# A change to a kernel

A Trainium2 kernel in raw Bass. Each change is traced through the code before it is run; then its result is given, and at the end why.

## The inputs

From the reference program:

~~~python
D_MODEL = 1024
BATCH = 1
SEQ = 512
DEPTH = 2
N_A_LAYERS = DEPTH // 2
N_B_LAYERS = DEPTH - N_A_LAYERS
D_FF = ((8 * D_MODEL // 3 + 255) // 256) * 256
N_FFN_PER_LAYER = 2
POOL_WINDOWS = (2, 4, 8, 16)
POOL_GROUPS = len(POOL_WINDOWS)
POOL_GROUP_DIM = D_MODEL // POOL_GROUPS
ATTN_GROUPS = ((128, 1), (512, 4), (2048, 16))
N_ATTN_GROUPS = len(ATTN_GROUPS)
HEAD_DIM = 64
HEADS_PER_GROUP = D_MODEL // (2 * HEAD_DIM)
QKV_WIDTH = N_ATTN_GROUPS * HEADS_PER_GROUP * HEAD_DIM
O_WIDTH = HEADS_PER_GROUP * HEAD_DIM
ROPE_THETA = 10000.0
N_NORMS_PER_LAYER = 6
RMS_EPS = 1e-6
NEG_BIG = -1e30
CTX_LEN = 256
GRID_W = 64
N_MIXERS = 4
GROUP_W = D_MODEL // N_MIXERS
D_MIX = GROUP_W * N_MIXERS
HG_DK = 64
HG_DV = 64
HG_HEADS = GROUP_W // HG_DV
HG_CHUNK = 64
GA_HEADS = GROUP_W // HEAD_DIM
GA_KV = GA_HEADS // 2
DF_V = 64
DF_QK = DF_V // 2
DF_HEADS = GROUP_W // DF_V
WN_HEADS = GROUP_W // HEAD_DIM
WN_KV = WN_HEADS // 2
WINDOW = 128
Q_BLOCK = 128
LN_EPS = 1e-5
def setup_inputs(seed=0):
    out = dict(first_inputs(seed))
    for name, value in second_inputs(seed + 1).items():
        if name != "x":
            out[name + "_2"] = value
    return out
def setup_inputs(seed=0):
    import zlib
    import numpy as np
    out = dict(_drawn_inputs(seed))
    spreads = {}
    factors = {'ctx_2': 8.0,
     'c_ctx_2': 4.564,
     'b_ada_2': 7.286,
     'hg_lb_logits_2': 8.0,
     'hg_norm_g_2': 8.0,
     'ga_q_norm_g_2': 8.0,
     'ga_k_norm_g_2': 8.0,
     'df_lambda_2': 8.0,
     'df_subln_g_2': 8.0,
     'wn_sink_2': 8.0}
    for name, (base, spread) in spreads.items():
        noise = np.random.default_rng([zlib.crc32(name.encode()), seed]).standard_normal(out[name].shape)
        drawn = base * np.exp(spread * noise) if base else spread * noise
        out[name] = __import__('jax').numpy.asarray(drawn.astype(out[name].dtype))
    for name, factor in factors.items():
        out[name] = (out[name] * factor).astype(out[name].dtype)
    return out
~~~

## The kernel

This version passes the check below. Parts that the changes do not touch are left out, as marked.

~~~python
import math
from contextlib import ExitStack, nullcontext
import numpy as np
import concourse.bass as bass
from concourse import mybir
from concourse.alu_op_type import AluOpType as ALU
F32 = mybir.dt.float32
F32R = mybir.dt.float32r
BF16 = mybir.dt.bfloat16
I32 = mybir.dt.int32
ACT = mybir.ActivationFunctionType
AX = mybir.AxisListType
P = 128
D = 1024
KC = D // P
# ... lines 16 to 36 left out
FOUR = 4 * P
# ... lines 38 to 62 left out
def constants():
# ... lines 64 to 69 left out
    for d in range(P):
        first = (d // 32) % 2 == 0
        m[d + 32 if first else d - 32, d] = -1.0 if first else 1.0
# ... lines 73 to 77 left out
    for h in (16, 8):
# ... lines 79 to 83 left out
        first = ((p // h) % 2 == 0)[:, None]
        c[f"cos{h}"], c[f"sin{h}"] = np.cos(ang), np.where(first, -1.0, 1.0) * np.sin(ang)
# ... lines 86 to 100 left out
        (s >> (l + 1) == tt >> (l + 1)) & ((s >> l) % 2 == 0) & ((tt >> l) % 2 == 1) for l in range(NLOW - 1)]
    back = [s == tt] + [
        (s >> (l + 1) == tt >> (l + 1)) & ((s >> l) % 2 == 1) & ((tt >> l) % 2 == 0) for l in range(NLOW - 1)]
    levels = np.stack([np.stack(low, 1), np.stack(back, 1)], 1).reshape(P, -1).astype(np.float32)
# ... lines 105 to 113 stand in the diff
V_AT = (0, 0, 1, 0, 1, 1)
def tile_plan():
    plan = []
    def ffn(layer, i):
        f0 = 0
        for part in FF_PARTS:
            for j in range(part):
                plan.append(("cols", "ffn_w_gate", (layer, i), (f0 + j) * P))
                plan.append(("cols", "ffn_w_up", (layer, i), (f0 + j) * P))
            for m in range(KC):
                plan.append(("down", (layer, i), f0, part, m))
                if (layer, i) in ADA_FFNS and part != FF_PARTS[-1]:
                    n = sum(t[0] == "ada" for t in plan)
                    plan.append(("ada", n // 4, n % 4))
            f0 += part
    def pool():
        plan.extend(("cols", "pool_w_in", (0,), m * P) for m in range(KC))
        plan.extend(("group", g) for g in (0, 2))
        plan.extend(("cols", "pool_w_out", (0,), m * P) for m in range(KC))
    def attention():
        for hp in range(A_HEADS // 2):
            for g in range(3):
                plan.append(("cols", "attn_w_q", (0,), (g * 4 + hp) * P))
                plan.append(("cols", "w_k", (), (g * 4 + hp) * P))
                plan.append(("cols", "w_v", (), (g * 4 + hp) * P))
        plan.extend(("attn_o", m) for m in range(0, KC, 2))
    def mixers(layer):
        w = lambda c: plan.append(("cols", "w_in_2", (layer,), c * P))
        heads = lambda base, hp: plan.append(("heads", layer, base * P, hp))
# ... lines 143 to 145 left out
        for what, a in ATTEND_TILES:
            kind, hp = ATTENDS[a]
            if kind == "diff":
                w(dict(q=12, k=14, v=16, g=26)[what] + hp)
            elif what in "kv":
                w(dict(k=10, v=11)[what] + (10 if kind == "window" else 0))
            else:
                heads((8 if kind == "global" else 18) if what == "q" else (24 if kind == "global" else 28), hp)
        plan.extend(("mix_o", layer, m) for m in range(KC))
# ... lines 155 to 160 left out
    for layer in range(DEPTH):
# ... lines 162 to 165 left out
LOADED = [n for n, ada in enumerate(IS_ADA) if not ada]
NS = len(LOADED)
def even_runs(first, blocks):
    at = lambda b: [LOADED[first + 4 * b + j] for j in range(4)]
    b = 0
    while b < blocks:
        e, step = b + 1, None
        while e < blocks:
            d = {y - x for x, y in zip(at(e - 1), at(e))}
            if d not in ({4}, {8}) or (step is not None and d != {step}):
                break
            step = min(d)
            e += 1
        yield b, e - b, step or 4
# ... lines 180 to 182 left out
def lay_out_tiles(a):
    out = np.zeros((NT, P, KC, P), np.float32)
    for n, t in enumerate(tile_plan()):
        if t[0] == "cols":
            w = a[t[1]][t[2]][:, t[3]:t[3] + P]
        elif t[0] == "down":
            w = a["ffn_w_down"][t[1]][t[2] * P:(t[2] + t[3]) * P, t[4] * P:(t[4] + 1) * P]
        elif t[0] == "ada":
            layer, at = divmod(t[1] * FOUR, 3 * D)
            w = a["w_ada_2"][layer][t[2] * 2 * P:(t[2] + 1) * 2 * P, at:at + FOUR].reshape(2, P, 4, P).transpose(0, 2, 1, 3)
        elif t[0] == "heads":
            w = a["w_in_2"][t[1]][:, t[2]:t[2] + 2 * P].reshape(D, 4, HEAD)[:, [t[3], t[3] + 2]].reshape(D, P)
        elif t[0] == "mix_o":
            w = a["w_out_2"][t[1]][:, t[2] * P:(t[2] + 1) * P].reshape(4, 4, HEAD, P)
            w = np.stack([w[0], w[1][[0, 2, 1, 3]], w[2], w[3][[0, 2, 1, 3]]])
        elif t[0] == "group":
# ... lines 199 to 217 left out
def dilated_units():
    units = []
    for i in range(LQ):
        for h in range(2):
# ... lines 222 to 224 left out
            units.append((i, h, blocks))
    return units
def score_units(a, layer):
    kind, units = ATTENDS[a][0], []
    nq = NQ if layer < DEPTH - 1 else LQ
    heads = 2 if kind == "diff" else 1
    count = 2 * heads
    def unit(tiles, masks, h, of_ctx):
        if kind == "diff":
            lanes = [(HEAD * h + HEAD // 2 * m, HEAD // 2) for m in range(2)]
        else:
            lanes = [(HEAD * h_, HEAD) for h_ in range(2)]
        i = tiles[0][0]
        at = (i if not of_ctx or i >= LQ else nq + i) * count
        units.append(dict(tiles=tiles, masks=masks, lanes=lanes, n=tiles[0][3], h=2 * h, at=at, of_ctx=of_ctx, below=(nq + i) * count))
    for i in range(0, nq, 2):
        for h in range(heads):
            unit([(i + t, t * CTX, SEQ, CTX) for t in range(2)], [], h, True)
        for t in range(i, min(i + 2, LQ)):
            lo, hi = (max(t - 1, 0), min(t + 2, LQ)) if kind == "window" else (0, LQ)
            masks = [((j - lo) * P, "wprev" if j < t else "wnext") for j in range(lo, hi) if j != t and kind == "window"]
            for h in range(heads):
                unit([(t, 0, lo * P, (hi - lo) * P)], masks, h, False)
    return units
def value_groups(a, layer):
    kind, groups = ATTENDS[a][0], []
    for j in (LQ, LQ + 1):
        groups.append(dict(j=j, q0=0, n=SEQ, masks=[]))
    for j in range(LQ):
        lo, hi = (max(j - 1, 0), min(j + 2, LQ)) if kind == "window" else (0, LQ)
        masks = [((i - lo) * P, "wnext" if i > j else "wprev") for i in range(lo, hi) if i != j and kind == "window"]
        groups.append(dict(j=j, q0=lo * P, n=(hi - lo) * P, masks=masks))
    if layer < DEPTH - 1:
        for j in (LQ, LQ + 1):
            groups.append(dict(j=j, q0=SEQ, n=CTX, masks=[]))
    w = HEAD // 2 if kind == "diff" else HEAD
    out = [dict(g, m=m, lanes=[(HEAD * h + at, w, h) for h in range(2)]) for g in groups for m, at in enumerate(range(0, HEAD, w))]
    for i, g in enumerate(out):
        mine = [k for k, o in enumerate(out) if (o["q0"] == SEQ) == (g["q0"] == SEQ)]
# ... lines 264 to 340 stand in the diff
        self.n = {}
    def take(self, name, k=1):
        at = self.n.get(name, 0)
        self.n[name] = at + k
        return at
    def at(self, name):
        return self.n.get(name, 0)
# ... lines 348 to 352 left out
def build(nc, wts, par, con, tab, masks, levels, pos, x, ctx_in, out, scratch, stop=None):
    ctx = ExitStack()
    with ctx:
# ... lines 356 to 385 left out
        def mask(name):
            return mk[:, MASKS.index(name) * P:(MASKS.index(name) + 1) * P]
# ... lines 388 to 414 left out
        taken = sem("taken")
# ... lines 416 to 436 left out
        fv_ready, v_ready, aux_full, aux_done = sem("fv_ready"), sem("v_ready"), sem("aux_full"), sem("aux_done")
# ... lines 438 to 451 left out
        for layer in range(DEPTH):
            PHASES += [("ada", layer), ("scan", layer, 0), ("scan", layer, 1), ("attend", layer), ("mix", layer)]
        PHASES = PHASES[:stop]
        H_TOTAL = KC * (1 + sum(p[0] in ("ffn", "pool", "dilated", "mix") for p in PHASES))
# ... lines 456 to 464 left out
        LAST = len(ATTENDS) - 1
# ... lines 466 to 469 left out
        def fill_bank(fill):
            return 2 if fill in PROLOGUE and PROLOGUE.index(fill) % 2 else 4
        def lanes_of(a):
            return 4 if ATTENDS[a][0] == "diff" else 2
        def of_unit(v, a, u, at=None):
# ... lines 475 to 543 left out
        def halves(v, l):
# ... lines 545 to 558 left out
        def x_parts(layer=None):
# ... lines 560 to 594 left out
        def _(pool):
# ... lines 596 to 630 left out
            def low_parts(parts, ready):
                for src, hi, lo in parts:
                    pool.wait_ge(part_hi, c.take("part") + 1)
# ... lines 634 to 647 left out
        def _(act):
# ... lines 649 to 672 left out
            def loop_tiles(n0, blocks, after):
                for b, times, step in even_runs(n0 + 2, blocks):
                    with turns(act, times) as i:
                        for j in range(4):
# ... lines 677 to 679 left out
                            act.wait_ge(raw_in[at % RAW], i * (16 * step // RAW) + 16 * (at // RAW + 1))
# ... lines 681 to 700 left out
            def high_parts(parts):
                for src, hi, lo in parts:
                    act.wait_ge(part_ready, c.take("part") + 1)
                    act.activation(hi, src, ACT.Copy).then_inc(part_hi, 1)
            def h_squares():
                base = c.at("h")
# ... lines 707 to 711 left out
            def ffn(layer, i):
                h_squares()
                for part in FF_PARTS:
                    def silu(i, n, j):
                        if j % 2 == 0:
                            act.wait_ge(taken, i * 4 + (n + 1))
# ... lines 718 to 720 left out
                    if part != FF_PARTS[-1]:
                        tiles_loop(KC)
                exp_ln_tables()
                for m in range(KC):
                    tile()
                    if m:
                        act.wait_ge(taken, c.at("tile") - 1 + 4)
                        square(fo[:, m - 1, :])
                act.wait_ge(taken, c.at("tile") + 4)
# ... lines 730 to 743 left out
            def attend_dilated(scale):
                units = attention()
                q, k, v, p, pt, o = buffers()
                u0, g0 = c.at("unit"), c.at("group")
                ends = []
                for u in units:
                    ends.append(g0 + len(groups(u)) + (ends[-1] - g0 if ends else 0))
                def evacuate(i):
                    for b, blocks in enumerate(groups(units[i])):
# ... lines 753 to 760 left out
                for i, u in enumerate(units):
                    n = len(u["blocks"]) * P
                    act.wait_ge(neg_ready, u0 + i + 1)
                    if i >= len(p):
                        act.wait_ge(pt_full, ends[i - len(p)])
# ... lines 766 to 769 left out
                evacuate(len(units) - 1)
                c.take("unit", len(units))
            def dilated():
# ... lines 773 to 789 left out
                norm(taken, lambda k: n - 4 + k // 2 + 1 + 4, lambda k: fo[:, k, :])
# ... lines 791 to 802 left out
            def decays(s, t, way, layer):
# ... lines 804 to 808 left out
                last = t * P + (P - 1 if way == 0 else 0)
                act.activation(qi[s % 3], b, ACT.Exp)
                ins = act.activation(kd[s % 2], b, ACT.Exp, scale=-1.0, bias=sz[:, last:last + 1])
# ... lines 812 to 824 left out
            def scan(layer, hp):
                for j, what in enumerate("qgfif"):
                    n = tile()
                    if what in "qg":
                        v = (sq_q if what == "q" else sg)[:, 0:tokens(what, layer)]
                        act.wait_ge(taken, n + 1 + 4)
# ... lines 831 to 834 left out
                for way in range(2):
# ... lines 836 to 841 left out
                    for i in range(-1, NQ):
                        if i + 1 < NQ:
                            decays(s0 + i + 1, tiles_[i + 1], way, layer)
                        if i >= 0 and has_output(tiles_[i], layer):
# ... lines 846 to 849 left out
                            for rows, cols, l in far_products(way):
                                ins = act.activation(far[n % 2][rows, :, cols], ps[rows, 6:8, cols.start:cols.stop], ACT.Copy)
# ... lines 852 to 858 left out
            def head_rstd_of(fill, n_tok):
                act.wait_ge(aux_full, c.take("aux") + 1)
                b = banks(fill_bank(fill), n_tok)
                own(act.activation(b, b, ACT.Ln, bias=eps_c, scale=1.0 / HEAD))
                act.activation(b, b, ACT.Exp, scale=-0.5).then_inc(head_rstd, 1)
            def gate_silu(n_tok):
                act.wait_ge(gate_in, c.take("gate") + 1)
# ... lines 866 to 873 stand in the diff
                    n_tok = tokens(what, layer)
                    if what == "g":
                        gate_silu(n_tok)
                    elif ATTENDS[a][0] == "global" and what in "kq":
                        head_square(a, what, n_tok)
                def finish(fill):
                    what, a = fill
                    if what == "v":
                        c.take("aux")
                    elif ATTENDS[a][0] == "global" and what in "kq":
                        head_rstd_of(fill, tokens(what, layer))
                def exps(a, i):
                    u, scale = score_units(a, layer)[i], scale_of(ATTENDS[a][0])
                    act.wait_ge(negm_ready, c.take("scores") + 1)
                    m, d = of_unit(negm, a, u), of_unit(den2, a, u)
                    for t, (_, col_, _, n) in enumerate(u["tiles"]):
# ... lines 890 to 893 left out
                def rows(a):
                    n_i, n_l = out_tiles(layer), lanes_of(a)
                    act.wait_ge(scores_done, c.at("scores"))
                    if ATTENDS[a][0] == "window":
                        sunk = slice(LQ * n_l, (n_i + LQ) * n_l)
                        act.activation(esink[:, sunk], esink[:, sunk], ACT.Exp)
                    act.wait_ge(shrink_in, c.take("rows") + 1)
                    act.activation(shrink[:, 0:LQ * n_l], shrink[:, 0:LQ * n_l], ACT.Exp).then_inc(shrunk, 1)
                    act.wait_ge(den_given, c.at("rows"))
# ... lines 903 to 905 left out
                def weights(a, i):
                    g, scale = value_groups(a, layer)[i], scale_of(ATTENDS[a][0])
# ... lines 908 to 914 left out
                def end(a):
                    if ATTENDS[a][0] != "diff":
                        return
                    n_q = out_tiles(layer) * P
                    act.wait_ge(v_used, c.at("item"))
                    act.activation(osq[:, 0:n_q], banks(0, n_q), ACT.Square).then_inc(osq_ready, 1)
                    act.wait_ge(orms_full, c.take("orms") + 1)
# ... lines 922 to 928 stand in the diff
            def mix(layer):
                for m in range(KC):
                    tile()
                for k in range(KC):
# ... lines 933 to 951 left out
            run = dict(ffn=ffn, pool=pool, keep=keep, dilated=dilated, ada=ada_phase, scan=scan, attend=attend_phase, mix=mix)
# ... lines 953 to 955 left out
        def _(pe):
# ... lines 957 to 963 left out
            def mm3(outs, s, k, hi, lo, cols, start, stop):
                for w, x_, first, last in ((wh, hi, start, False), (wh, lo, False, False), (wl, hi, False, stop)):
                    for out_, at in zip(outs, cols):
                        ins = pe.matmul(out_, w[:, s, k * P:(k + 1) * P], x_(k, at), start=first, stop=last)
                return ins
            def settle():
                if c.at("tile"):
                    pe.wait_ge(taken, c.at("tile") + 4)
            def tiles_loop(n0, times, kn, hi, lo):
                with pe.Fori(0, times) as i:
                    for j in range(4):
                        pe.wait_ge(lo_done, i * 4 + (n0 + j + 1))
                        pe.wait_ge(taken, i * 4 + (n0 + j + 1))
# ... lines 977 to 979 left out
            def chunks(k, kn, hi, lo):
                tiles_loop(c.take("tile", k // 4 * 4), k // 4, kn, hi, lo)
                for j in range(k % 4):
                    n = tile()
                    pe.wait_ge(taken, n + 1)
# ... lines 985 to 991 left out
            def pair():
                n = tile()
                pe.wait_ge(taken, n + 3)
                return n, [2 * (n % 2), 2 * (n % 2) + 1]
            def down_and_ada(part):
                n0, g0 = c.take("tile", KC), c.take("ada group", KC // 4)
                with pe.Fori(0, KC // 4) as i:
                    for j in range(4):
                        n, at = n0 + j, LOADED[n0 + j] + 1
                        pe.wait_ge(lo_done, i * 4 + (n + 1))
                        pe.wait_ge(taken, i * 4 + (n + 1))
                        for k in range(part):
                            ins = mm3([ps[:, n % 4, 0:SEQ]], n % SPLIT, k, a_hi, a_lo, [0], k == 0, k == part - 1)
# ... lines 1005 to 1034 left out
            def first_two(tiles):
                n0, x0 = c.take("tile", 2), c.take("x", KC)
                pe.wait_ge(lo_done, n0 + 2)
                for k in range(KC):
                    pe.wait_ge(x_ready, x0 + k + 1)
                    for j, (bb, rr) in enumerate(tiles):
# ... lines 1041 to 1049 left out
            def ffn(layer, i):
# ... lines 1051 to 1053 left out
                for number, part in enumerate(FF_PARTS):
                    chunks(2 * part - (2 if number == 0 else 0), KC, x_hi, x_lo)
                    wait_a(part)
                    if part != FF_PARTS[-1]:
                        if has_ada(layer, i):
                            down_and_ada(part)
                        else:
                            chunks(KC, part, a_hi, a_lo)
                for m in range(KC):
                    n = tile()
                    pe.wait_ge(taken, n + 1)
                    for k in range(part):
                        ins = mm3([ps[:, n % 4, :]], n % SPLIT, k, a_hi, a_lo, [0], k == 0, k == part - 1)
# ... lines 1067 to 1092 left out
            def settle_but_this(n):
                pe.wait_ge(taken, n + 4)
            def attend_dilated():
                units = attention()
# ... lines 1097 to 1099 left out
                def scores(i):
                    u = units[i]
                    if i >= 2:
                        pe.wait_ge(p_ready, u0 + i - 1)
                    if i >= 1 and over(u) and over(units[i - 1]):
                        pe.wait_ge(p_ready, u0 + i)
                    for b, n in key_runs(i, u):
                        g, j, _ = u["blocks"][b]
                        masked = [a for a in range(b, b + n) if u["blocks"][a][2] is not None]
                        out_ = slot(i, u)[:, b * P:(b + n) * P]
                        ins = pe.matmul(out_, q(u, g), k(u, g, j, n), start=True, stop=not masked, skip_group_check=True)
                        for a in masked:
                            ins = pe.matmul(slot(i, u)[:, a * P:(a + 1) * P], mask("ident"), mask(u["blocks"][a][2]),
                                            start=False, stop=a == masked[-1], skip_group_check=True)
                    ins.then_inc(s_full, 1)
                def transposes(i):
                    u = units[i]
                    pe.wait_ge(p_ready, u0 + i + 1)
                    for b, blocks in enumerate(groups(u)):
# ... lines 1119 to 1124 left out
                        evacuated.append((name, c.at(name)))
                        for a, blk in enumerate(blocks):
                            ins = pe.transpose(ps[:, g % 2, a * P:(a + 1) * P], p[i % len(p)][:, blk * P:(blk + 1) * P], ident)
                        ins.then_inc(pt_full, 1)
                def values(i, last_group):
                    u = units[i]
# ... lines 1131 to 1135 left out
                    for b, (g, j, m) in enumerate(u["blocks"]):
                        ins = pe.matmul(o_psum, pt[i % 2][:, b * P:(b + 1) * P], v(u, g, j), start=b == 0, stop=b == n - 1)
                    ins.then_inc(o_full, 1)
                scores(0)
                ends = []
                for i in range(len(units)):
                    if i + 1 < len(units):
                        scores(i + 1)
                    transposes(i)
                    ends.append(len(evacuated))
                    if i >= 1:
                        values(i - 1, ends[i - 1])
                values(len(units) - 1, ends[-1])
                c.take("unit", len(units))
# ... lines 1150 to 1159 left out
            def dilated():
# ... lines 1161 to 1164 left out
                for hp in range(A_HEADS // 2):
                    settle()
                    for g in range(3):
                        for what in range(3):
                            n = tile()
                            pe.wait_ge(taken, n + 1)
# ... lines 1171 to 1176 left out
                            if what:
                                pe.wait_ge(taken, n + 4)
# ... lines 1179 to 1186 left out
                for m in range(0, KC, 2):
                    n, bb = pair()
                    for b in range(2):
                        for k in range(4):
                            blk = b * 4 + k
                            for w, x_, first, last in ((wh, ah, k == 0, False), (wh, al, False, False), (wl, ah, False, k == 3)):
                                ins = pe.matmul(ps[:, bb[b], :], w[:, n % SPLIT, blk * P:(blk + 1) * P],
                                                x_[:, (KC + k) * SEQ:(KC + k + 1) * SEQ], start=first, stop=last)
# ... lines 1195 to 1205 left out
            def products(s, t, way, full):
                pe.wait_ge(ops_ready, s + 1)
                if full:
# ... lines 1209 to 1223 left out
                    for h in range(2):
                        r = slice(HEAD * h, HEAD * (h + 1))
                        for rows, cols, l in far_products(way):
                            ins = pe.matmul(ps[rows, 6 + h, cols], level(s, l)[r, rows], level(s, l)[r, cols], start=True, stop=True)
# ... lines 1228 to 1231 left out
            def step(s, t, full):
# ... lines 1233 to 1245 left out
            def scan(layer, hp):
                if hp == 0:
                    settle()
                    n = c.at("tile")
                    first_two([([2 * ((n + j) % 2), 2 * ((n + j) % 2) + 1], runs(tokens(what, layer))) for j, what in enumerate("qg")])
                for j, what in enumerate("qgfif"):
# ... lines 1252 to 1256 left out
                for way in range(2):
# ... lines 1258 to 1260 left out
                    for i in range(-1, NQ):
                        if i + 1 < NQ:
                            products(s0 + i + 1, tiles_[i + 1], way, has_output(tiles_[i + 1], layer))
                        if i >= 0:
                            step(s0 + i, tiles_[i], has_output(tiles_[i], layer))
                get(d2p, "d2p")
                turn_outputs(so, out_tiles(layer), 6)
            def add_mask(lanes, name, last):
                for out_ in lanes:
# ... lines 1270 to 1284 stand in the diff
                    what, a = fill
                    at = fill_bank(fill) * 512
                    if what == "v":
                        pe.wait_ge(fv_ready, c.take("fv") + 1)
                        for i in range(NQ):
                            ins = pe.transpose(flat[:, at + i * P:at + (i + 1) * P], fv2[:, i * P:(i + 1) * P], ident)
                        c.take("aux")
                        ins.then_inc(aux_full, 1)
                    elif ATTENDS[a][0] == "global" and what in "kq":
# ... lines 1294 to 1296 left out
                        c.take("aux")
                        ins.then_inc(aux_full, 1)
                def scores(a, i):
                    (qh, ql), (kh, kl) = parts_of(Q_AT[a]), parts_of(K_AT[a])
                    u = score_units(a, layer)[i]
                    if i == 0:
                        c.take("parts", len(FIRST_TILES[a]))
                        pe.wait_ge(parts_ready, c.at("parts"))
                        pe.wait_ge(lrow_ready, c.at("rows"))
                        pe.wait_ge(o_free, c.at("ended"))
                        if a == 0:
                            pe.wait_ge(exp_done, c.at("item"))
                    pe.wait_ge(scores_done, c.take("scores"))
                    for q_tile, col_, tok, n in u["tiles"]:
                        for number, (x_, y_) in enumerate(((qh, kh), (qh, kl), (ql, kh))):
                            for lane, (r0, w) in enumerate(u["lanes"]):
                                ins = pe.matmul(ps[:, 6 + lane, col_:col_ + n], x_[r0:r0 + w, q_tile * P:(q_tile + 1) * P], y_[r0:r0 + w, tok:tok + n],
                                                start=number == 0 and col_ == 0, stop=number == 2 and not u["masks"], skip_group_check=True)
                    for number, (col_, name) in enumerate(u["masks"]):
                        ins = add_mask([ps[:, 6 + lane, col_:col_ + P] for lane in range(2)], name, number == len(u["masks"]) - 1)
                    ins.then_inc(scores_full, 1)
                def rows(a):
                    pe.wait_ge(lcol_ready, c.take("rows") + 1)
                    for i in range(out_tiles(layer)):
                        ins = pe.transpose(flat[:, 6 * 512 + i * P:6 * 512 + (i + 1) * P], lcol[:, i * P:(i + 1) * P], ident)
                    ins.then_inc(lt_full, 1)
                def weights(a, i):
                    (qh, ql), (kh, kl) = parts_of(Q_AT[a]), parts_of(K_AT[a])
# ... lines 1325 to 1335 stand in the diff
                    outs = [ps[:, weight_bank(a, i, lane), 0:g["n"]] for lane in range(2)]
                    q = slice(g["q0"], g["q0"] + g["n"])
                    key = slice(g["j"] * P, (g["j"] + 1) * P)
                    for number, (x_, y_) in enumerate(((kh, qh), (kl, qh), (kh, ql), (None, None))):
                        for lane, (r0, w, h) in enumerate(g["lanes"]):
                            r = slice(r0, r0 + w)
                            stat, mov = (ones_r[r, :], lrow[r, q]) if x_ is None else (x_[r, key], y_[r, q])
                            ins = pe.matmul(outs[lane], stat, mov, start=number == 0, stop=number == 3 and not g["masks"], skip_group_check=True)
                            if number == 3 and not g["masks"]:
                                ins.then_inc(st_full, 1)
                    for number, (at_, name) in enumerate(g["masks"]):
                        ins = add_mask([o_[:, at_:at_ + P] for o_ in outs], name, number == len(g["masks"]) - 1)
                    if g["masks"]:
                        ins.then_inc(st_full, 2)
                def values(a, i):
# ... lines 1351 to 1356 stand in the diff
                        vv = (nlv if g["m"] else v2)[V_AT[a]][:, g["j"] * P + HEAD * h:g["j"] * P + HEAD * (h + 1)]
                        pe.matmul(flat[HEAD * h:HEAD * (h + 1), g["q0"]:g["q0"] + g["n"]], vv, pring[t % len(pring)][:, 0:g["n"]],
                                  start=g["first"], stop=g["last"], skip_group_check=True).then_inc(v_used, 1)
                def end(a):
                    c.take("ended")
                    if ATTENDS[a][0] == "diff":
                        pe.wait_ge(osq_ready, c.take("osq") + 1)
                        pe.wait_ge(lrow_ready, c.at("rows"))
                        for b, (at_, w) in enumerate(runs(out_tiles(layer) * P)):
# ... lines 1366 to 1372 stand in the diff
            def mix(layer):
                wait_a(KC)
                settle()
                n_tok = out_tiles(layer) * P
# ... lines 1377 to 1380 left out
                for k in range(KC):
                    get(d2p, "d2p")
                    for b, (at, w) in enumerate(runs(n_tok)):
                        ins = pe.matmul(ps[:, 4 + b, 0:w], ones, hc[:, k, at:at + w], start=k == 0, stop=k == KC - 1)
                give(ins, p2d, "p2d")
                for k in range(KC):
                    get(a2p, "a2p")
                    for b, (at, w) in enumerate(runs(n_tok)):
# ... lines 1389 to 1392 left out
            run = dict(ffn=ffn, pool=pool, keep=lambda: None, dilated=dilated, ada=lambda layer: None, scan=scan, attend=attend_phase, mix=mix)
# ... lines 1394 to 1396 left out
        def _(dve):
# ... lines 1398 to 1416 left out
            def took(ins, n):
                ins.then_inc(taken, 1)
                dve.wait_ge(taken, n + 5)
# ... lines 1420 to 1426 left out
            def to_parts(parts, ready, name, form):
                x0 = c.take(name, KC)
                for k, (t, hi, lo) in enumerate(parts):
# ... lines 1430 to 1445 left out
            def down_loop(first, with_ada=False):
                n0 = c.take("tile", KC)
                with dve.Fori(0, KC // 4) as i:
                    for j in range(4):
# ... lines 1450 to 1453 left out
                        if first:
                            dve.tensor_copy(dst, src).then_inc(taken, 1)
                        else:
                            dve.tensor_tensor(dst, dst, src, ALU.add).then_inc(taken, 1)
                    if with_ada:
                        g = c.at("ada group")
                        rows = ada_rows[:, bass.ds(i * FOUR + g % 4 * FOUR, FOUR)]
                        dve.wait_ge(ada_done, i * 4 + 4 * (g + 1))
                        dve.tensor_copy(rows, ps[0:2, 6, :]).then_inc(ada_taken, 1)
                if with_ada:
                    c.take("ada group", KC // 4)
                dve.wait_ge(taken, n0 + KC + 4)
            def ffn_phase(layer, i):
                x_from_h(norm_gain(layer, 4 * i))
                for number, part in enumerate(FF_PARTS):
                    n0 = c.take("tile", 2 * part)
                    s0, o0, a0 = c.take("sil", part), c.take("own", part), c.take("a", part)
                    with dve.Fori(0, part // 2) as it:
                        for j in range(2):
# ... lines 1473 to 1476 left out
                            dve.tensor_tensor(tt[:, j, :], sil[:, j, :], ps[:, (n0 + 2 * j + 1) % 4, :], ALU.mult).then_inc(taken, 2)
                            dve.wait_ge(taken, it * 4 + (n0 + 2 * j + 6))
# ... lines 1479 to 1481 left out
                    dve.wait_ge(a_ready, a0 + part)
                    if number < len(FF_PARTS) - 1:
                        down_loop(number == 0, has_ada(layer, i))
# ... lines 1485 to 1495 left out
            def pool():
                x_from_h(norm_gain(0, 2))
                own(dve.memset(pads[:, :, 0:PAD], 0.0))
                for m in range(KC):
# ... lines 1500 to 1502 left out
                    step, src = 1, 0
                    while step < w:
                        dst = 1 if src != 1 else 2
                        own(dve.tensor_tensor(pads[:, dst, PAD:], pads[:, src, PAD:], pads[:, src, PAD - step:PAD + SEQ - step], ALU.add))
                        src, step = dst, 2 * step
# ... lines 1508 to 1548 left out
            def attend_dilated(scale):
                units = attention()
# ... lines 1551 to 1588 left out
            def dilated():
# ... lines 1590 to 1593 left out
                for hp in range(A_HEADS // 2):
                    for g in range(3):
                        for what in range(3):
# ... lines 1597 to 1602 left out
                            if what:
                                get(p2d, "p2d")
                                last = qk1[:, 2 * g + what - 1, :]
# ... lines 1606 to 1617 left out
            def ada_phase(layer):
# ... lines 1619 to 1626 left out
                if layer == 0:
# ... lines 1628 to 1634 left out
                    for l in range(DEPTH):
                        for a in range(2):
                            one = col("dfl", (l * 4 + 2 * a) * 32, 32)
# ... lines 1638 to 1652 left out
            def finish(layer, gates, gain, chunk):
# ... lines 1654 to 1672 left out
            def operands(s, t, way, full):
                dve.wait_ge(decay_ready, s + 1)
                b = slice(t * P, (t + 1) * P)
                last = P - 1 if way == 0 else 0
                own(dve.tensor_copy(sd[:, s % 4:s % 4 + 1], qi[s % 3][:, last:last + 1]))
                if full:
                    dve.tensor_tensor(qi[s % 3], qi[s % 3], sq_q[:, b], ALU.mult)
                    for l in range(LEVELS):
                        w = halves(level(s, l), l)
                        k_, q_ = halves(sk[:, b], l)[way], halves(sq_q[:, b], l)[1 - way]
# ... lines 1683 to 1744 left out
            def scan(layer, hp):
                for j, (what, dst) in enumerate(zip("qgfif", (sq_q, sg, sz, so, sz2))):
# ... lines 1747 to 1772 left out
                finish(layer, sg, col("hgn", layer), hp)
            def fill_take(a, layer, what):
                kind, n_tok = ATTENDS[a][0], tokens(what, layer)
# ... lines 1776 to 1780 left out
                elif what == "g":
                    took(dve.tensor_copy(sg2[:, 0:n_tok], src), n)
                    dve.sem_inc(gate_in, 1)
                elif kind == "global":
# ... lines 1785 to 1794 left out
            def fill_end(a, layer, what):
                kind, n_tok = ATTENDS[a][0], tokens(what, layer)
                if what == "g":
                    return
                if what == "v":
                    dve.wait_ge(aux_full, c.take("aux") + 1)
                    v = v2[V_AT[a]]
                    own(dve.tensor_copy(v, banks(fill_bank((what, a)), TOK)))
                    dve.sem_inc(aux_done, 1)
                    if kind == "diff":
                        own(dve.tensor_scalar(nlv[V_AT[a]], v, lamc[:, layer:layer + 1], None, ALU.mult))
                    dve.sem_inc(v_ready, 1)
# ... lines 1807 to 1809 left out
                if kind == "global":
                    c.take("aux")
# ... lines 1812 to 1814 left out
                    dve.sem_inc(aux_done, 1)
# ... lines 1816 to 1820 left out
                own(dve.tensor_tensor(tbuf, tbuf, tb[:, z + SEQ:z + 2 * SEQ], ALU.mult))
                own(dve.tensor_tensor(ta, ta, tbuf, ALU.add))
                own(dve.tensor_copy(hi[:, 0:SEQ], ta))
                c.take("parts")
# ... lines 1825 to 1832 stand in the diff
                def scores(a, i):
                    kind, hp = ATTENDS[a]
                    u, scale = score_units(a, layer)[i], scale_of(kind)
                    dve.wait_ge(scores_full, c.take("scores") + 1)
                    n_t = len(u["tiles"])
                    both = ps[:, 6:8, 0:n_t * u["n"]].rearrange("p a (t n) -> p a t n", t=n_t)
                    m = of_unit(negm, a, u)
                    own(dve.tensor_reduce(m, both, AX.X, ALU.max))
                    if not u["of_ctx"]:
                        dve.wait_ge(negm_ready, c.at("scores") - 1)
                        ins = dve.scalar_tensor_tensor(m, m, -scale, of_unit(negm, a, u, u["below"]), ALU.mult, ALU.min)
                    elif kind == "window":
                        sinks = pr[:, PAR_AT["sink"] + layer * 4 + hp:PAR_AT["sink"] + layer * 4 + hp + 3:2]
                        sinks = sinks.unsqueeze(2).to_broadcast([P, 2, n_t])
                        own(dve.scalar_tensor_tensor(m, m, scale, sinks, ALU.mult, ALU.max))
                        own(dve.tensor_tensor(of_unit(esink, a, u), sinks, m, ALU.subtract))
                        ins = dve.tensor_scalar(m, m, -1.0, None, ALU.mult)
                    else:
                        ins = dve.tensor_scalar(m, m, -scale, None, ALU.mult)
                    ins.then_inc(negm_ready, 1)
                def rows(a):
                    kind, scale = ATTENDS[a][0], scale_of(ATTENDS[a][0])
                    n_i, n_l = out_tiles(layer), lanes_of(a)
                    near_, ctx_ = slice(0, LQ * n_l), slice(n_i * n_l, (n_i + LQ) * n_l)
                    dve.wait_ge(negm_ready, c.at("scores"))
# ... lines 1858 to 1860 left out
                    dve.wait_ge(shrunk, c.take("rows") + 1)
# ... lines 1862 to 1866 left out
                    dve.wait_ge(lnd_ready, c.at("rows"))
# ... lines 1868 to 1873 left out
                    of = lambda v: v.rearrange("p (i a) -> p i a", a=n_l)
                    dve.tensor_copy(to[:, :, :, 0], of(hcol[:, 0:cols].bitcast(F32)))
                    dve.tensor_tensor(to[:, :, :, 1], of(nr), of(hcol[:, 0:cols].bitcast(F32)), ALU.subtract).then_inc(lcol_ready, 1)
                def end(a):
                    kind, hp = ATTENDS[a]
                    n_q = out_tiles(layer) * P
                    dve.wait_ge(gate_ready, c.take("gate") + 1)
                    c.take("item", 2 * len(value_groups(a, layer)))
                    dve.wait_ge(v_used, c.at("item"))
                    t = sg2[:, 0:n_q]
                    if kind == "diff":
                        dve.wait_ge(orms_ready, c.take("orms") + 1)
                        own(dve.scalar_tensor_tensor(t, t, col("dfg", layer), banks(6, n_q), ALU.mult, ALU.mult))
                    own(dve.tensor_tensor(t, banks(0, n_q), t, ALU.mult))
# ... lines 1888 to 1894 stand in the diff
            def mix(layer):
                n = out_tiles(layer) * P
                for m in range(KC):
                    t = area((4 + m % 2) * TOK, TOK)
                    take_wide(t, n)
                    for s, (at, w) in enumerate(((0, SEQ), (SEQ, n - SEQ))):
# ... lines 1901 to 1927 left out
            dve.sem_inc(taken, 4)
            dve.sem_inc(h_ready, KC)
            c.take("h", KC)
            run = dict(ffn=ffn_phase, pool=pool, keep=lambda: None, dilated=dilated, ada=ada_phase, scan=scan, attend=attend_phase, mix=mix)
# ... lines 1932 to 1948 left out
def program(nc, arrays, stop=None):
    args = []
    for name in _PROGRAM_INPUTS:
        v = arrays[name]
        args.append(nc.dram_tensor(name + "_dram", v.shape, mybir.dt.from_np(v.dtype), kind="ExternalInput").ap())
# ... lines 1954 to 1964 left out
~~~

## The check

Each version is built for the chip and then run in the instruction-level simulator with its race detector on. The run must end, and the outputs must be finite and agree with the reference within bounds. A version can fail by a data race, a semaphore race, a deadlock, NaN or inf, wrong values, a read of memory that it has not written, or a refusal by the build. The simulator fills memory that was never written with NaN and refuses most reads of bytes that still belong to an earlier tile. The race detector takes semaphore waits and drains, with what follows from them, as order. Queue order serves between TensorE's matmuls and transposes, except in the row-tile case below; on another engine it does not order a compute instruction's write after an earlier compute instruction's read, whatever the distance. It also counts as data races, when nothing orders them, two engines on one PSUM bank and 32-partition quadrant, reads included; two matmuls from different row tiles of one tiling mode into one bank and quadrant; and two Pool instructions in which different Q7 cores both read or both write the same 16 partitions, the cores being counted from each operand's start partition. A wait on an engine's compute instruction covers its earlier compute instructions. Most reads of SBUF or PSUM bytes last written under another tensor's name are refused, padding included.

## Change 1, to the kernel above

~~~diff
--- before.py
+++ after.py
@@ -105,9 +105,9 @@
     return con, masks, levels
 ATTENDS = (("global", 0), ("global", 1), ("diff", 0), ("diff", 1), ("window", 0), ("window", 1))
 FIRST_TILES = ("kq", "q", "qk", "qk", "qk", "q")
-PROLOGUE = [("k", 0), ("q", 0), ("v", 0), ("q", 1), ("g", 0)]
-BESIDE = [[("q", 2), ("k", 2)], [("v", 2), ("g", 1), ("q", 3), ("k", 3)], [("v", 3), ("g", 2), ("q", 4), ("k", 4)],
-          [("v", 4), ("g", 3), ("q", 5)], [("g", 4)], [("g", 5)]]
+PROLOGUE = [("k", 0), ("q", 0), ("v", 0), ("q", 1), ("q", 2)]
+BESIDE = [[("k", 2), ("g", 0), ("v", 2)], [("g", 1), ("q", 3), ("k", 3), ("v", 3)], [("q", 4), ("g", 2), ("k", 4)],
+          [("q", 5), ("g", 3), ("v", 4)], [("g", 4)], [("g", 5)]]
 ATTEND_TILES = PROLOGUE + [t for f in BESIDE for t in f]
 Q_AT = (5, "e1", 4, 5, 6, "e0")
 K_AT = (6, 6, "e0", 7, "e1", "e1")
@@ -264,77 +264,79 @@
         g["first"], g["last"] = i == mine[0], i == mine[-1]
     return out
 def attend_steps(layer):
-    steps, late = [], []
-    def add(*step):
-        if step[0] == "scores":
-            flush()
-        steps.append(step)
-        if step[0] == "scores":
-            late.append(("exps", *step[1:]))
-        elif step[0] in ("half", "weights"):
-            flush()
-    def flush():
-        while late:
-            steps.append(late.pop())
-    units = [[("scores", a, u) for u in range(len(score_units(a, layer)))] for a in range(len(ATTENDS))]
-    def fill_steps(fills):
-        return [("half", f, part) for f in fills for part in range(2)]
-    def half(step):
-        add(*step)
-        if step[2] and step[1][0] != "g":
-            return [("finish", step[1])]
-        return []
-    ends = []
-    first = units[0][:]
-    for step in fill_steps(PROLOGUE):
-        ended = half(step)
-        for e in ends:
-            add(*e)
-        ends = ended
-        if PROLOGUE.index(step[1]) > 1 and first and (step[1][0], step[2]) != ("v", 0):
-            add(*first.pop(0))
-    halves = fill_steps(BESIDE[0])
-    for one in first:
-        add(*one)
-        if len(first) - first.index(one) == 1:
-            ends += half(halves.pop(0))
-    flush()
-    add("rows", 0)
-    ends += half(halves.pop(0))
+    steps, ends = [], []
+    def scores(a, u):
+        steps.extend([("scores", a, u), ("exps", a, u)])
+    def quarter(f, part):
+        steps.append(("quarter", f, part))
+        if part == 3 and f[0] != "g":
+            ends.append(("finish", f))
+    def finishes():
+        steps.extend(ends)
+        ends.clear()
+    quarters = lambda fills: [(f, part) for f in fills for part in range(4)]
+    units = [len(score_units(a, layer)) for a in range(len(ATTENDS))]
+    for f, part in quarters(PROLOGUE[:2]):
+        quarter(f, part)
+        if part == 1:
+            finishes()
+    done = 0
+    for number, (f, part) in enumerate(quarters(PROLOGUE[2:])):
+        quarter(f, part)
+        if part == 1:
+            finishes()
+        if number % 2 and number > 1 and done < units[0]:
+            scores(0, done)
+            done += 1
+    beside = quarters(BESIDE[0])
+    while done < units[0]:
+        scores(0, done)
+        finishes()
+        done += 1
+        if done < units[0]:
+            quarter(*beside.pop(0))
+            quarter(*beside.pop(0))
+    quarter(*beside.pop(0))
+    finishes()
+    quarter(*beside.pop(0))
+    finishes()
+    steps.append(("rows", 0))
+    quarter(*beside.pop(0))
+    finishes()
     for a in range(len(ATTENDS)):
-        last = a == len(ATTENDS) - 1
-        n = len(value_groups(a, layer))
+        n, last = len(value_groups(a, layer)), a == len(ATTENDS) - 1
         if a:
-            halves = fill_steps(BESIDE[a])
-        tail = halves.pop() if len(halves) > 1 else None
-        scores = [] if last else units[a + 1]
-        add("weights", a, 0)
+            beside = quarters(BESIDE[a])
+        tail = beside.pop()
+        m = 0 if last else units[a + 1]
+        wait = 2 if a == 3 else 0
+        due = [[u for u in range(m) if wait + u * (n - 1 - wait) // m == i] for i in range(n)]
+        fill = [[q for j, q in enumerate(beside) if j * n // len(beside) == i] for i in range(n)]
         for i in range(n):
+            if i == 0:
+                steps.append(("weights", a, 0))
+            for u in due[i][:1]:
+                scores(a + 1, u)
             if i + 1 < n:
-                add("weights", a, i + 1)
-            for e in ends:
-                add(*e)
-            ends = []
-            mine = [s for u, s in enumerate(scores) if u * (n - 2) // len(scores) == i]
-            here = [s for j, s in enumerate(halves) if j * (n - 1) // len(halves) == i]
-            while mine or here:
-                if mine and (i or not here):
-                    add(*mine.pop(0))
-                if here:
-                    ends += half(here.pop(0))
+                steps.append(("weights", a, i + 1))
+            finishes()
+            before = len(fill[i]) // 2 if len(due[i]) > 1 else 0
+            for q in fill[i][:before]:
+                quarter(*q)
+            for u in due[i][1:]:
+                scores(a + 1, u)
             if i == n - 1 and not last:
-                flush()
-                for e in ends:
-                    add(*e)
-                ends = []
-                add("rows", a + 1)
-            add("values", a, i)
-        flush()
-        if tail:
-            ends += half(tail)
-        add("end", a)
-    for e in ends:
-        add(*e)
+                for q in fill[i]:
+                    quarter(*q)
+                finishes()
+                steps.append(("rows", a + 1))
+            steps.append(("values", a, i))
+            if i < n - 1 or last:
+                for q in fill[i][before:]:
+                    quarter(*q)
+        quarter(*tail)
+        steps.append(("end", a))
+    finishes()
     return steps
 class Tally:
     def __init__(self):
@@ -866,8 +868,8 @@
                 act.activation(sg2[:, 0:n_tok], sg2[:, 0:n_tok], ACT.Silu).then_inc(gate_ready, 1)
                 exp_ln_tables()
             def attend_phase(layer):
-                def half(fill, part):
-                    if part == 0:
+                def quarter(fill, part):
+                    if part < 3:
                         return
                     what, a = fill
                     tile()
@@ -922,7 +924,7 @@
                     b = banks(6, n_q)
                     own(act.activation(b, b, ACT.Ln, bias=eps_c, scale=1.0 / HEAD))
                     act.activation(b, b, ACT.Exp, scale=-0.5).then_inc(orms_ready, 1)
-                run_ = dict(half=half, finish=finish, exps=exps, rows=rows, weights=weights, end=end)
+                run_ = dict(quarter=quarter, finish=finish, exps=exps, rows=rows, weights=weights, end=end)
                 for step, *at in attend_steps(layer):
                     if step in run_:
                         run_[step](*at)
@@ -1270,15 +1272,15 @@
                     ins = pe.matmul(out_, mask("ident"), mask(name), start=False, stop=last, skip_group_check=True)
                 return ins
             def attend_phase(layer):
-                def half(fill, part):
+                def quarter(fill, part):
                     n, cols, bank = c.at("tile"), runs(tokens(fill[0], layer)), fill_bank(fill)
                     if part == 0:
                         pe.wait_ge(lo_done, n + 1)
                         pe.wait_ge(taken, n + (3 if fill in PROLOGUE else 4))
                         pe.wait_ge(aux_done, c.at("aux"))
-                    for k in range(part * KC // 2, (part + 1) * KC // 2):
+                    for k in range(part * KC // 4, (part + 1) * KC // 4):
                         ins = mm3([ps[:, bank + b, 0:w] for b, (_, w) in enumerate(cols)], n % SPLIT, k, m_hi, m_lo, cols, k == 0, k == KC - 1)
-                    if part:
+                    if part == 3:
                         ins.then_inc(tile_done, 1)
                         c.take("tile")
                 def finish(fill):
@@ -1325,11 +1327,10 @@
                     g = value_groups(a, layer)[i]
                     if i == 0:
                         pe.wait_ge(lrow_ready, c.at("rows"))
-                        c.take("v", sum(w == "v" for w, of in ATTEND_TILES if of == a))
-                        pe.wait_ge(v_ready, c.at("v"))
-                        pe.wait_ge(taken, c.at("attend base") + len(PROLOGUE) - 1 + 4)
-                        pe.wait_ge(aux_done, c.at("aux"))
                         pe.wait_ge(exp_done, c.at("item"))
+                        if a == 0:
+                            pe.wait_ge(taken, c.at("attend base") + len(PROLOGUE) - 1 + 4)
+                            pe.wait_ge(aux_done, c.at("aux"))
                     c.take("item", 2)
                     if i >= rounds(a):
                         pe.wait_ge(exp_done, c.at("item") - 2 * rounds(a))
@@ -1351,6 +1352,8 @@
                     g = value_groups(a, layer)[i]
                     if i == 0:
                         pe.wait_ge(o_free, c.at("ended"))
+                        c.take("v", sum(w == "v" for w, of in ATTEND_TILES if of == a))
+                        pe.wait_ge(v_ready, c.at("v"))
                     for lane, (r0, w, h) in enumerate(g["lanes"]):
                         t = c.take("value")
                         pe.wait_ge(exp_done, t + 1)
@@ -1366,7 +1369,7 @@
                             ins = pe.matmul(ps[:, 6 + b, 0:w], const("blk"), osq[:, at_:at_ + w], start=True, stop=True)
                         ins.then_inc(orms_full, 1)
                 c.n["attend base"] = c.at("tile")
-                run_ = dict(half=half, finish=finish, scores=scores, rows=rows, weights=weights, values=values, end=end)
+                run_ = dict(quarter=quarter, finish=finish, scores=scores, rows=rows, weights=weights, values=values, end=end)
                 for step, *at in attend_steps(layer):
                     if step in run_:
                         run_[step](*at)
@@ -1825,8 +1828,8 @@
                 dve.tensor_tensor(lo[:, 0:SEQ], ta, hi[:, 0:SEQ].bitcast(F32), ALU.subtract).then_inc(parts_ready, 1)
                 dve.wait_ge(parts_ready, c.at("parts"))
             def attend_phase(layer):
-                def half(fill, part):
-                    if part:
+                def quarter(fill, part):
+                    if part == 3:
                         fill_take(fill[1], layer, fill[0])
                 def finish(fill):
                     fill_end(fill[1], layer, fill[0])
@@ -1888,7 +1891,7 @@
                     dve.sem_inc(o_free, 1)
                     y = 2 * ["scan", "global", "diff", "window"].index(kind) + hp
                     split(t, ahk(y, TOK)[:, 0:n_q], alk(y, TOK)[:, 0:n_q], a_ready, "a")
-                run_ = dict(half=half, finish=finish, scores=scores, rows=rows, end=end)
+                run_ = dict(quarter=quarter, finish=finish, scores=scores, rows=rows, end=end)
                 for step, *at in attend_steps(layer):
                     if step in run_:
                         run_[step](*at)
~~~

### Trace

1. The hunks in order.
   - `PROLOGUE`/`BESIDE`: q2 replaces g0 in the prologue; the rest is reordered. Touches tile order, banks 2-5 and part slots.
   - `attend_steps`: quarters replace halves, exps follow scores at once, and scores, finishes and rows move.
   - ACT: `half` becomes `quarter`, acting only at part 3.
   - PE: `quarter` covers KC/4 chunks and increments `tile_done` at part 3.
   - PE `weights`: the `v_ready` wait goes; `taken` and `aux_done` waits stay for a == 0 only.
   - PE `values`: gains the `v` count and `v_ready` wait.
   - DVE: takes at part 3. The dispatch dicts are renamed.

2. Tile order. New sequence: k0 q0 v0 q1 q2 k2 g0 v2 g1 q3 k3 v3 q4 g2 k4 q5 g3 v4 g4 g5. That is 20, the same set as before. `for what, a in ATTEND_TILES` lays the weights out in the same order, so layout and consumption agree if the steps issue quarters in list order. They do: `beside.pop(0)`, `fill`, then `tail` last.

3. Chunks. KC = 8, so parts cover 0-1, 2-3, 4-5 and 6-7. `k == 0` starts in part 0, `k == KC - 1` stops in part 3. `c.at("tile")` moves only at part 3, so `n % SPLIT` is constant over a fill. ACT's `tile()` and DVE's take still come once per fill.

4. Prologue banks. k0, v0 and q2 use bank 4; q0 and q1 use bank 2.
   - finish(k0) follows q0 part 1, finish(q0) follows v0 part 1, finish(v0) follows q1 part 1, finish(q1) follows q2 part 1.
   - v0 part 0 needs bank 4 after finish(k0), and `pe.wait_ge(aux_done, c.at("aux"))` counts it. q1 part 0 counts q0's; q2 part 0 counts v0's.
   - q2's `taken >= n + 3` leaves only q1, in bank 2, untaken. k2 is outside the prologue, waits n + 4, and so sees q2 taken.

5. Scores of a = 0. Non-last layer has 7 units, the last layer 6. Steps 3, 5, 7, 9 and 11 of the second loop place five.
   - Non-last: scores 5, finish q2, k2 parts 0-1, scores 6, k2 part 2, k2 part 3, finish k2, rows(0), g0 part 0.
   - Last: scores 5, finish q2, k2 part 0, part 1, rows(0), part 2.
   - Every wait in these steps (`parts_ready`, `negm_ready`, `scores_done`) is met by an earlier step or by another engine in the same step.

6. Do finishes collide with fills inside the groups? A v finish writes bank 4, so a quarter of the next fill issued before it would be overwritten. In `BESIDE`, v2, v3 and v4 are each last in their list. Their part 3 is `tail`; the finish comes in the next a at i = 0, before any quarter of that list. The global fills are all in the prologue, and PE's finish does nothing for the other q and k fills. Next: could a second take precede a finish? Takes are four quarters apart; the largest load per i is 15 quarters over 6 groups, three at most, and `finishes()` runs on each i. It cannot.

7. Are parts counted in the right order? Finishes run k0 q0 q1 q2 k2 q3 k3 q4 k4 q5. `FIRST_TILES` cumulates to 2, 3, 5, 7, 9, 10, matching that order.
   - scores(2) start in a = 1 and need k2: non-last finishes before rows(0); in the last layer k2's parts 2 and 3 are the first two quarters left, done early in a = 0.
   - scores(3) start in a = 2 before `finishes()` and need k3: its part 3 is index 11, at 11*8//15 = 5 or 11*6//15 = 4, and the finish is one trip later, still in a = 1.
   - scores(4) need k4, whose part 3 is the tail of a = 2, finished in a = 3 at i = 0; `wait = 2` holds the scores until i = 2.
   - scores(5) need q5, first in BESIDE[3].
   So PE never waits on a later step.

8. Score placement. `wait + u * (n - 1 - wait) // m` stays at or below n - 2: for n = 8, m = 14 two per trip on i 0-6; for n = 6, m = 12 at most three. All precede rows(a + 1). For a = 5, m = 0, the comprehension over `range(0)` never divides.

9. scores(a + 1, 0) now sits before weights(a, 1), except at a = 3. Do its writes to negm and banks 6-7 meet rows(a)? PE waits `lrow_ready` at `c.at("rows")`, and earlier `lcol_ready`; DVE then waits `scores_full`. So DVE's reads of negm in rows(a), which precede its `lcol_ready` increment, are ordered before the new write.

10. Removed waits in `weights`. For a = 0, `taken` at base + 4 + 4 covers k0, q0, v0, q1, and `aux_done` covers q1's finish in bank 2. Later fills use bank 4 only. `weight_bank` is left out; nothing printed puts weights in banks 4-5, where fills stay live beside them.

11. `v_ready` in `values`. Counts 1, 1, 2, 3, 4 for a = 0 to 4, and 4 again. v4 finishes in a = 4 at i = 0, before values(4, 0), so the moved wait is satisfiable; in the old place it would have preceded the finish.
   - Does v3 overwrite `v2[0]` while a = 1 reads it? v3's take of part 3 follows values(1, n - 1), and DVE's copy waits `aux_full` from transposes queued after those matmuls. By the Trainium skill's TensorE page matmuls complete in program order, so the reads are over. v4 into `v2[1]` follows a = 2 likewise.

12. Part slots. q2 to slot 4, read until end(2), which writes y = 4. q3 to 5 in a = 1, after q0's last use. q4 to 6 in a = 2, after a = 1's keys. k4 to e1 in a = 2, after q1. q5 to e0 in a = 3, after k2. Each write after q2's follows DVE's `v_used` wait in the earlier end. Slot 4's use before the prologue is in lines left out.

13. Gate buffer `sg2`. g0 is taken before end(0); g1 is first in BESIDE[1], after end(0). Does the take's write follow split's reads on the same engine? Between them DVE runs finish(v2) with `own(...)`, whose wait covers earlier instructions, assuming `own` waits on its instruction; its body is left out. Each g precedes its own end, so `gate_ready` is reached. g5 after end(4) keeps its old neighbours.

14. Deadlock over the shared list. `values` waits on earlier ACT weights, and weights(i + 1) before values(i) is the old order. `lo_done` depends on ACT's `tile()` of earlier fills. Diff ends exchange `osq_ready`, `orms_full`, `orms_ready` within one step in an acyclic chain. No cycle appears.

15. Weighing: no fault followed. The riskiest access is the v3 copy into `v2[0]`, closed by the `aux_full` wait; second is bank 4 beside v finishes, closed by v being last in each list. Remaining doubt lies in left-out helper lines and slot aliases. The forecast is a pass.

Verdict before the run: it passes the check (chance of passing: 82 in 100).

### Result

The version passed the check. It also gave the right result on a Trainium2 chip.

## Why change 1 passed

A near version deadlocked:

~~~text
DeadlockException: Deadlock detected!
simulate(): machine quiescent with 11 timeline(s) still parked — deadlock:
  Core 0: PE waits for DVE, DVE waits for PE.
  The program has branches, so an instruction said to be still to come may never run.
  Core 0: PE is stuck at I-16704 (EventSemaphore, just before kernel.py:1345): v_ready (Sem160) is 3 and must be >= 4. DVE I-25815 (EventSemaphore, just before kernel.py:1842) would add 1, but comes 6 instructions after I-25804, where DVE is stuck; 4 more instructions would add to it.
[cut]
~~~

From that version to this one:

~~~diff
--- before.py
+++ after.py
@@ -1328,9 +1328,8 @@
                     if i == 0:
                         pe.wait_ge(lrow_ready, c.at("rows"))
-                        c.take("v", sum(w == "v" for w, of in ATTEND_TILES if of == a))
-                        pe.wait_ge(v_ready, c.at("v"))
-                        pe.wait_ge(taken, c.at("attend base") + len(PROLOGUE) - 1 + 4)
-                        pe.wait_ge(aux_done, c.at("aux"))
                         pe.wait_ge(exp_done, c.at("item"))
+                        if a == 0:
+                            pe.wait_ge(taken, c.at("attend base") + len(PROLOGUE) - 1 + 4)
+                            pe.wait_ge(aux_done, c.at("aux"))
                     c.take("item", 2)
                     if i >= rounds(a):
@@ -1354,4 +1353,6 @@
                     if i == 0:
                         pe.wait_ge(o_free, c.at("ended"))
+                        c.take("v", sum(w == "v" for w, of in ATTEND_TILES if of == a))
+                        pe.wait_ge(v_ready, c.at("v"))
                     for lane, (r0, w, h) in enumerate(g["lanes"]):
                         t = c.take("value")
~~~

The riskiest place is the projection of v4. `("v", 4)` stands last in `BESIDE[3]`, so its fourth quarter is the `tail` of a = 3. Its finish is emitted by `finishes()` in a = 4 at i = 0, after `weights` for i = 0 and i = 1. That finish makes PE transpose v4 and raise `aux_full`; only then does DVE copy it and run `dve.sem_inc(v_ready, 1)`.

The `v` count rises to 1, 1, 2, 3, 4, 4 over the six attends, so a = 4 needs 4. The near version took that count in `weights` at i == 0, ahead of PE's own transposes. Its message fits: PE I-16704 has `v_ready` at 3 and needs 4, while DVE I-25815 would add the missing one but sits six instructions behind I-25804. That distance fits the start of scores(5, 0), which the step list puts between `weights` for i = 0 and the v4 finish; it waits on `scores_full`, which PE raises only in a step that also follows the blocked wait. The five increments outstanding fit one left in the first attend layer and four in the second.

This version puts `pe.wait_ge(v_ready, c.at("v"))` in `values`, where V is first read. Values for i = 0 follow `finishes()`, so the transposes precede the wait in PE's stream, and the matmul still cannot read V early. The rule comes from the code: an engine must not wait for an increment that depends on its own later instruction. The message confirms the cycle.

The trace in hindsight. Step 11 decided it: it found that in `weights` the wait "would have preceded the finish", which is the near version's deadlock.

Step 6: "The global fills are all in the prologue" is false; g0 and g1 are global and stand in `BESIDE`, though a gate has no finish.

Step 7: "k2's parts 2 and 3 are the first two quarters left" is false; in the last layer part 2 is issued right after rows(0), so only part 3 remains for a = 0.

Step 12: "k4 to e1 in a = 2" is incomplete; its finish writes in a = 3 at i = 0.

Steps 10, 12 and 13 rested partly on the omitted `weight_bank`, slot aliases and `own`. The simulator pass settles these for that check; the chip run showed only a right result.

To carry over. When a shared step list is reordered, check for each wait on an engine whether the awaited increment depends on that same engine's later steps. Here the `v_ready` wait belongs at the first use of V, after the finish that issues the transposes.
